# A change to a kernel

A Trainium2 kernel in raw Bass. Each change is traced through the code before it is run; then its result is given, and at the end why.

## The inputs

From the reference program:

~~~python
D_MODEL = 1024
BATCH = 1
SEQ = 1024
DEPTH = 1
GRID_W = 64
N_MEM = 256
HEAD_DIM = 64
NA_HEADS = 8
NA_WIDTH = NA_HEADS * HEAD_DIM
NA_KH = 8
NA_KW = 16
RW_HEADS = 4
RW_WIDTH = RW_HEADS * HEAD_DIM
RW_LORA_W = 64
RW_LORA_A = 64
RW_LORA_G = 128
RW_PROJ = 3 * RW_WIDTH + 2 * RW_LORA_W + 2 * RW_LORA_A + RW_LORA_G
MEM_HEADS = 4
MEM_WIDTH = MEM_HEADS * HEAD_DIM
D_MIX = NA_WIDTH + RW_WIDTH + MEM_WIDTH
P_IN = 3 * NA_WIDTH + RW_PROJ + MEM_WIDTH
MOE_GROUPS = 4
MOE_EXPERTS_PER_GROUP = 4
MOE_EXPERTS = MOE_GROUPS * MOE_EXPERTS_PER_GROUP
MOE_TOP_K = 2
MOE_D_FF = 512
MOE_BLOCK = 128
RMS_EPS = 1e-6
RW_GN_EPS = 64e-5
kernel_name = 'hybrid_natten_rwkv7_hmoe_encoder'
~~~

The reference program's inputs, by name, type and shape:

~~~text
x: float32 [1, 1024, 1024]
mem: float32 [1, 256, 1024]
attn_norm_w: float32 [1, 1024]
w_in: float32 [1, 1024, 2944]
na_q_norm_w: float32 [1, 64]
na_k_norm_w: float32 [1, 64]
na_rpb: float32 [1, 8, 15, 31]
rw_mu_prev: float32 [1, 1152]
rw_mu_next: float32 [1, 1152]
rw_w0: float32 [1, 2, 256]
rw_w2: float32 [1, 2, 64, 256]
rw_a0: float32 [1, 2, 256]
rw_a2: float32 [1, 2, 64, 256]
rw_g2: float32 [1, 128, 256]
rw_k_k: float32 [1, 256]
rw_k_a: float32 [1, 256]
rw_r_k: float32 [1, 4, 64]
rw_ln_w: float32 [1, 256]
rw_ln_b: float32 [1, 256]
mem_norm_w: float32 [1, 1024]
w_mem_kv: float32 [1, 1024, 512]
mem_q_norm_w: float32 [1, 64]
mem_k_norm_w: float32 [1, 64]
w_out: float32 [1, 1024, 1024]
ffn_norm_w: float32 [1, 1024]
moe_w_group: float32 [1, 1024, 4]
moe_b_group: float32 [1, 4]
moe_w_expert: float32 [1, 1024, 16]
moe_b_expert: float32 [1, 16]
moe_w_gate: float32 [1, 16, 1024, 512]
moe_w_up: float32 [1, 16, 1024, 512]
moe_w_down: float32 [1, 16, 512, 1024]
~~~

## The kernel

This version passes the check below. Parts that the changes do not touch are left out, as marked.

~~~python
from contextlib import ExitStack
import math
import concourse.bass as bass
from concourse import mybir
F32 = mybir.dt.float32
I32 = mybir.dt.int32
ALU = mybir.AluOpType
ACT = mybir.ActivationFunctionType
AX = mybir.AxisListType
ds = bass.ds
P = 128
D = 1024
KD = D // P
SEQ = 1024
TT = SEQ // P
NMEM = 256
HD = 64
GRID_W = 64
ROWS = SEQ // GRID_W
KH, KW = 8, 16
# ... lines 21 to 23 left out
C_Q, C_K, C_V, C_RW, C_MQ, C_ALL = 0, 4, 8, 12, 21, 23
RWC = C_MQ - C_RW
CHUNK = 64
NCH = SEQ // CHUNK
# ... lines 28 to 34 left out
DECAY = math.exp(-0.5)
# ... lines 36 to 42 left out
NPC = _n
# ... lines 44 to 54 left out
def counter(nc, stack, name):
    sem = stack.enter_context(nc.semaphore(name))
    nc.gpsimd.sem_inc(sem, ONE)
    return sem
def dma_counter(nc, stack, name):
    return stack.enter_context(nc.semaphore(name))
# ... lines 61 to 63 left out
S_R, S_K, S_V, S_LW, S_LA, S_LG = (C_RW + n for n in (0, 2, 4, 6, 7, 8))
S_BONUS = (S_R, S_R + 1)
UNITS = [(d, p) for d in range(2) for p in range(RW_PAIRS)]
HALVES = [(h, half) for h in range(2) for half in range(2)]
SIDE = 32
def step_chunk(i, d):
    return i if d == 0 else NCH - 1 - i
def norm_transpose(nc, s, src, tiles, dst, w_col, room, tag):
    with ExitStack() as c:
        xn = c.enter_context(nc.sbuf_tensor("nt_xn" + tag, [P, 2, D], F32))
        sq = c.enter_context(nc.sbuf_tensor("nt_sq" + tag, [P, D], F32))
        st = c.enter_context(nc.sbuf_tensor("nt_st" + tag, [P, 2, 4], F32))
        spare = c.enter_context(nc.sbuf_tensor("nt_spare" + tag, [P, 1], F32))
        ps = c.enter_context(nc.psum_tensor("nt_ps" + tag, [P, 2, KD, P], F32))
# ... lines 78 to 83 left out
        stored = counter(nc, c, "nt_stored" + tag)
# ... lines 85 to 140 left out
def memory_kv(nc, s):
    with ExitStack() as c:
        w = s.kv_w
        ps = c.enter_context(nc.psum_tensor("kv_ps", [P, 4, 512], F32))
# ... lines 145 to 170 left out
def bias_table(pool, s, filled, placed):
    rpb = s.inp["na_rpb"]
    row = 15 * GRID_W
    H = 2 * NA_PAIRS
# ... lines 175 to 181 left out
    for h in range(H):
        src = bass.AP(rpb.tensor, h * 15 * 31 + KW - 1 - KW // 2, [[0, 49], [31, 15], [1, KW]])
        pool.dma_start(spot(h, 8 * row, [[row + 1, 49], [GRID_W, 15], [1, KW]]), src).then_inc(placed, 16)
        n += 1
    for qc in [*range(8), *range(57, 64)]:
        cs = min(max(qc - KW // 2, 0), GRID_W - KW)
        src = bass.AP(rpb.tensor, cs - qc + KW - 1, [[15 * 31, H], [31, 15], [1, KW]])
        pool.dma_start(spot(0, qc * row + cs, [[GRID_W * row, H], [GRID_W, 15], [1, KW]]), src).then_inc(placed, 16)
        n += 1
    pool.wait_ge(placed, 16 * n)
ORDER = [S_LW, S_K, S_K + 1, S_LA, S_R, S_R + 1, S_LG, S_V, S_V + 1, *range(C_Q, C_Q + 4), *range(C_K, C_K + 4),
# ... lines 193 to 196 left out
def projection(nc, s):
    with ExitStack() as c:
        def sb(name, shape):
            return c.enter_context(nc.sbuf_tensor("pj_" + name, shape, F32))
# ... lines 201 to 207 stand in the diff
        ps = c.enter_context(nc.psum_tensor("pj_ps", [P, 2, 2, 512], F32))
        ps_n = c.enter_context(nc.psum_tensor("pj_ps_n", [P, SEQ], F32))
        ps_g = c.enter_context(nc.psum_tensor("pj_ps_g", [P, 2, 512], F32))
        loaded = [sem(f"loaded{u}") for u in range(2)]
        zeroed, filled, bias_filled, bias_placed, stored = sem("zeroed"), s.filled, s.bias_filled, s.bias_placed, s.unit_stored
        done, out0, rw_out, plain_out = (sem(n) for n in ("done", "out0", "rw_out", "plain_out"))
        squared, sum_ready, std_ready, normed, own = (sem(n) for n in ("squared", "sum", "std", "normed", "own"))
        prepared, tanh_in, sig_in = (sem(n) for n in ("prepared", "tanh_in", "sig_in"))
        round_done, taken, lora_in = (sem(n) for n in ("round_done", "taken", "lora_in"))
        kk_scaled, kk_squared, kk_rooted, kk_ready = (sem("kk_" + n) for n in ("scaled", "squared", "rooted", "ready"))
        cum_ready, exped, exped_part, scaled, kd_ready, bonus_ready, b_ready, unit_ready = (
            sem(n) for n in ("cum", "exped", "exped_part", "scaled", "kd", "bonus", "b", "unit_ready"))
        a_out, a_stored, a_in, finished, t_stored = (sem(n) for n in ("a_out", "a_stored", "a_in", "finished", "t_stored"))
# ... lines 221 to 225 left out
        dt = s.mixT[:, 3, :].rearrange("p (g j) -> p g j", j=SIDE)
        zero = s.proj[:, 0, :]
        w2, a2, g2 = (s.proj[:, 2, n * 256:(n + 1) * 256] for n in range(3))
        kk_sq = [s.proj[:, S_V + p, :] for p in range(RW_PAIRS)]
        key_sum = [s.proj[:, 3, :], s.proj[:, S_LG, :]]
        lw = [s.proj[:, C_V + d, :] for d in range(2)]
# ... lines 232 to 238 stand in the diff
        ti = [square(s.proj[:, S_LA, :]), square(spare_unit[:, SEQ:2 * SEQ])]
        tmp = s.proj[:, S_LG, :]
        tanh_lw, sig_lg = s.proj[:, S_LW, :], s.proj[:, S_LG, :]
        memory_k = s.mkT[:, :, :].rearrange("p a n -> p (a n)")
        def chunks(ap):
            return ap.rearrange("p (c t) -> p c t", t=CHUNK)
        def kk(p):
            return s.mixT[:, 6 + p, :]
        def item(t):
            if t == 1:
                return 0, memory_k, s.par("mk_w", 1)
            if FIRST_NORMED <= t < FIRST_NORMED + 10:
                n = t - FIRST_NORMED
                return 1 + n, s.proj[:, ORDER[t - 1], :], (qw[:, 0:1] if n < 4 else s.par("nak_w", 1) if n < 8 else qw[:, 1:2])
            return None
        @block.gpsimd
        def _(pool):
# ... lines 256 to 259 left out
            bias_table(pool, s, bias_filled, bias_placed)
            pool.wait_ge(filled, 16 * (NBLK - SURE))
            for p in range(RW_PAIRS):
                pool.wait_ge(kk_ready, p + 1)
# ... lines 264 to 289 stand in the diff
                    sp.wait_ge(stored[0], 32)
                sp.dma_start(dst.rearrange("p i j -> p (i j)"), s.a_dram[p]).then_inc(a_in, 16)
            def store_inverses(p):
                sp.wait_ge(finished, p + 1)
                for d, src in enumerate((ti[p], am[p])):
                    sp.dma_start(s.t_dram[p, d * 64:(d + 1) * 64], src[d * 64:(d + 1) * 64, :, :].rearrange("p i j -> p (i j)")).then_inc(t_stored, 16)
            for t, col in enumerate(ORDER):
                if t >= 2:
                    sp.wait_ge(done, 2 * (t - 1))
                sp.dma_start(w[:, t % 2, :, :], w_in[:, :, col * P:(col + 1) * P]).then_inc(loaded[t % 2], 16)
                if t == 1:
# ... lines 301 to 307 stand in the diff
            for p in range(RW_PAIRS):
                store_inverses(p)
            sp.wait_ge(t_stored, 64)
        @block.tensor
        def _(pe):
            rounds = 0
            def begin():
                nonlocal rounds
                if rounds:
                    pe.wait_ge(taken, rounds)
                rounds += 1
            def lora(lhsT, rhs):
                begin()
                for half in range(2):
                    mm = pe.matmul(ps_g[:, half, :], lhsT, rhs[:, half * 512:(half + 1) * 512], start=True, stop=True)
                mm.then_inc(round_done, 1)
            def decay(d, p):
                lora(w2[d * HD:(d + 1) * HD, p * P:(p + 1) * P], tanh_lw[d * HD:(d + 1) * HD, :])
            def rate(d, p):
                lora(a2[d * HD:(d + 1) * HD, p * P:(p + 1) * P], s.proj[d * HD:(d + 1) * HD, S_LA, :])
# ... lines 328 to 344 stand in the diff
                for k in range(8):
                    tok = slice((part * 8 + k) * CHUNK, (part * 8 + k + 1) * CHUNK)
                    for h in range(2):
                        p0, p1 = h * HD, (h + 1) * HD
                        mm = pe.matmul(ps_g[p0:p1, h, k * HD:(k + 1) * HD], s.proj[p0:p1, S_V + p, tok], s.ident[p0:p1, p0:p1], start=True, stop=True)
                mm.then_inc(round_done, 1)
            for t in range(C_ALL):
# ... lines 352 to 356 left out
                for half in range(2):
# ... lines 358 to 369 left out
                    now = 2 * t + half + 1
# ... lines 371 to 379 left out
                    if now in (9, 10):
                        rate(now - 9, 0)
                    if now == 13:
                        pe.wait_ge(cum_ready, 1)
                    if now == 14:
                        pe.wait_ge(exped, 2)
                    if now in (13, 14):
                        decay(now - 13, 1)
                    if now in (15, 16):
                        pe.wait_ge(b_ready, now - 14)
# ... lines 390 to 410 stand in the diff
                act.wait_ge(round_done, (7 if p else 1) + d)
                act.activation(lw[d].rearrange("p (a n) -> p a n", a=2), ps_g[:, :, :], ACT.Sigmoid, bias=s.par("w0", 4)[:, 2 * d + p:2 * d + p + 1])\
                    .then_inc(taken, 1)
            def rate(d, p):
                act.wait_ge(round_done, (9 if p else 5) + d)
                act.activation(a[d].rearrange("p (a n) -> p a n", a=2), ps_g[:, :, :], ACT.Sigmoid, bias=s.par("a0", 4)[:, 2 * d + p:2 * d + p + 1])\
                    .then_inc(taken, 1)
            def exponents(d, p):
# ... lines 419 to 426 stand in the diff
            def key_square(p):
                act.wait_ge(kk_scaled, p + 1)
                act.activation(kk_sq[p], kk(p), ACT.Square).then_inc(kk_squared, 1)
            def key_root(p):
# ... lines 431 to 440 stand in the diff
                o.then_inc(taken, 1)
            for t, col in enumerate(ORDER):
                if item(t) is not None:
# ... lines 444 to 450 left out
                if t == 2:
                    key_square(0)
                    exponents(0, 0)
# ... lines 454 to 462 stand in the diff
                    ln = rows.shape[1]
                    act.wait_ge(sum_ready, n + 1)
                    if n:
                        act.wait_ge(normed, n)
                    act.activation(std[:, 0:ln], ps_n[:, 0:ln], ACT.Sqrt, bias=s.eps, scale=1.0 / HD).then_inc(std_ready, 1)
                if t == 1:
                    decay(0, 0)
                if t == 4:
                    rate(0, 0)
                if t == 6:
# ... lines 473 to 484 stand in the diff
                    act.wait_ge(prepared, 1)
                    act.activation(s.proj[:, col, :], both, ACT.Copy, scale=keep[:, col - C_RW:col - C_RW + 1]).then_inc(out0, 1)
                else:
# ... lines 488 to 499 left out
                if t == 6:
                    decay(1, 1)
                    act.wait_ge(rw_out, 7)
# ... lines 503 to 514 stand in the diff
            def then(ins):
                nonlocal count
                count += 1
                ins.then_inc(own, 1)
                dve.wait_ge(own, count)
            def shifted(t):
                n = ORDER[t] - C_RW
                src, dst = ps[:, t % 2, :, :].rearrange("p a b -> p (a b)"), s.proj[:, ORDER[t], :]
                dve.wait_ge(out0, t + 1)
                then(dve.scalar_tensor_tensor(out=dst[:, 1:], in0=src[:, :-1], scalar=s.par("mu_p", RWC)[:, n:n + 1], in1=dst[:, 1:],
                                              op0=ALU.mult, op1=ALU.add))
                dve.scalar_tensor_tensor(out=dst[:, :-1], in0=src[:, 1:], scalar=s.par("mu_n", RWC)[:, n:n + 1], in1=dst[:, :-1],
                                         op0=ALU.mult, op1=ALU.add).then_inc(rw_out, 1)
            def normalise(t):
                n, rows, weight = item(t)
                ln = rows.shape[1]
                dve.wait_ge(std_ready, n + 1)
                then(dve.reciprocal(std[:, 0:ln], std[:, 0:ln]))
                dve.scalar_tensor_tensor(out=rows, in0=rows, scalar=weight, in1=std[:, 0:ln], op0=ALU.mult, op1=ALU.mult).then_inc(normed, 1)
            def scale_key(p):
                dve.wait_ge(rw_out, 2 + p)
                dve.tensor_scalar(kk(p), s.proj[:, S_K + p, :], s.par("k_k", 2)[:, p:p + 1], None, ALU.mult).then_inc(kk_scaled, 1)
            def key_direction(p):
                dve.wait_ge(taken, 3 + p)
                then(dve.tensor_scalar(kk_sq[p], kk_sq[p], 1e-12, None, ALU.max))
                then(dve.reciprocal(kk_sq[p], kk_sq[p]))
                dve.tensor_tensor(kk(p), kk(p), kk_sq[p], ALU.mult).then_inc(kk_ready, 1)
# ... lines 542 to 588 stand in the diff
            def invert_rows(p, rows):
                for i in rows:
                    tm = tmp[:, 0:i * i].rearrange("p (c j) -> p c j", j=i)
                    then(dve.tensor_tensor(tm, am[p][:, i:i + 1, 0:i].to_broadcast([P, i, i]), ti[p][:, 0:i, 0:i], ALU.mult))
                    then(dve.tensor_reduce(ti[p][:, 0:i, i], tm, AX.X, ALU.add))
            def finish(p):
                dve.tensor_copy(am[p][64:128, :, :], ti[p][64:128, :, :].rearrange("p i j -> p j i")).then_inc(finished, 1)
            for n, name in enumerate(("naq_w", "mq_w")):
                then(dve.tensor_scalar(qw[:, n:n + 1], s.par(name, 1), HD ** -0.5, None, ALU.mult))
            then(dve.tensor_tensor(keep[:, :], s.par("mu_p", RWC), s.par("mu_n", RWC), ALU.add))
            dve.tensor_scalar(keep[:, :], keep[:, :], -1.0, 1.0, ALU.mult, ALU.add).then_inc(prepared, 1)
# ... lines 600 to 608 left out
            cumulate(1, 0)
# ... lines 610 to 615 left out
            for d in range(2):
                update_key(d, 0)
            sum_keys(0)
# ... lines 619 to 659 stand in the diff
    pairs = MEM_PAIRS if memory else NA_PAIRS
    nk = NMEM if memory else KH * GRID_W
    kt = nk // P
# ... lines 663 to 666 left out
    with ExitStack() as c:
        def sb(name, shape):
            return c.enter_context(nc.sbuf_tensor(f"at{tag}_{name}", shape, F32))
        def sem(name):
            return counter(nc, c, f"at{tag}_{name}")
# ... lines 672 to 685 left out
        zeroed, q_ready, v_copied, v_turned, v_ready = (sem(n) for n in ("zeroed", "q", "vcopy", "vturn", "vready"))
        bias_in = [sem(f"bias{u}") for u in range(2)]
        scored, biased, exped, inv_sum, normed = (sem(n) for n in ("scored", "biased", "exped", "invsum", "normed"))
        turned, pt_ready, summed, stored = (sem(n) for n in ("turned", "pt", "summed", "stored"))
# ... lines 690 to 695 left out
        def lay_out(eng, j):
            for h in range(2):
                p0, p1 = h * HD, (h + 1) * HD
# ... lines 699 to 718 left out
        def _(pe):
            def body(j, i, u):
                pe.wait_ge(q_ready, j * 2 + 2 + ONE)
                def turn_values():
                    pe.wait_ge(v_copied, j + 1 + ONE)
                    for b in range(vb):
                        pe.wait_ge(v_ready, j * vb + max(b - 1, 0) + ONE)
                        for m in range(4 * b, min(4 * b + 4, nv)):
                            mm = pe.transpose(ps_v[:, b % 2, (m % 4) * P:(m % 4 + 1) * P], vst[:, m * HD:m * HD + P], s.ident)
                        mm.then_inc(v_turned, 1)
# ... lines 729 to 759 left out
        def _(dve):
# ... lines 761 to 767 left out
            def body(j, i, u):
                if not memory:
                    dve.wait_ge(bias_in[u], i * 16 + 16 + ONE)
                for r in range(G + 4):
# ... lines 772 to 785 left out
                    if r >= 4:
                        q = r - 4
                        dve.wait_ge(summed, j * G + q + 1 + ONE)
                        for h in range(2):
                            p0, p1 = h * HD, (h + 1) * HD
                            o = dve.tensor_copy(s.mixT[p0:p1, ds(j + c_mix, 1), q * HD:(q + 1) * HD],
                                                ps_o[p0:p1, q % 2, p0:p1].unsqueeze(1))
                        o.then_inc(stored, 1)
            each_pair(dve, body)
        @block.scalar
        def _(act):
            def body(j, i, u):
                if not memory:
                    act.wait_ge(v_turned, j * vb + ONE)
                    act.activation(vst[:, :].unsqueeze(1), s.proj[:, ds(j + C_V, 1), :], ACT.Copy).then_inc(v_copied, 1)
# ... lines 801 to 819 left out
def scan(nc, s):
    NU = len(UNITS)
    with ExitStack() as c:
        def sb(name, shape):
            return c.enter_context(nc.sbuf_tensor("sc_" + name, shape, F32))
        def sem(name):
# ... lines 826 to 833 stand in the diff
        lm = sb("lm", [P, NU, 512])
        btv = sb("btv", [P, NU, 256])
        wu = sb("wu", [P, NU, 4, HD])
# ... lines 837 to 843 stand in the diff
        w_sum, w_out, first_sum, first_out, low_sum, low_out, u_sum, u_out, y_sum, y_out, s_out = (
            sem(n) for n in ("w_sum", "w_out", "first_sum", "first_out", "low_sum", "low_out", "u_sum", "u_out", "y_sum", "y_out", "s_out"))
        nc.all_engine_barrier()
        block = c.enter_context(nc.Block())
        def matrix(d, h, chunk, half):
            return ((d * 2 + h) * NCH + chunk) * 2 + half
        @block.sync
# ... lines 851 to 866 stand in the diff
                if i >= 4:
                    sp.wait_ge(u_sum, NU * (i - 3))
                for q, (h, half) in enumerate(HALVES):
                    for d in range(2):
                        src = bass.AP(s.t_dram.tensor, matrix(d, h, step_chunk(i, d), half) * SIDE * SIDE,
                                      [[SIDE, SIDE], [P * SIDE * SIDE, 2], [1, SIDE]])
                        sp.dma_start(ring[q * SIDE:(q + 1) * SIDE, i % 4, 2 * d:2 * d + 2, q * SIDE:(q + 1) * SIDE], src).then_inc(ring_in[i % 4], 16)
            for i in range(NCH):
                load_units(i)
# ... lines 876 to 912 stand in the diff
                    if n == 0:
                        pe.wait_ge(ring_in[i % 4], 128 * (i // 4 + 1))
                    pe.wait_ge(w_out, at + 1)
                    pe.matmul(ps[:, n, 1, 256:320], t_inv[:, n, :], wu[:, n, 0, :], start=True, stop=True).then_inc(first_sum, 1)
                for n in range(NU):
                    at = i * NU + n
                    pe.wait_ge(first_out, at + 1)
                    pe.matmul(ps[:, n, 1, 320:384], lm[:, n, 0:P], wu[:, n, 1, :], start=True, stop=True).then_inc(low_sum, 1)
                for n in range(NU):
                    at = i * NU + n
                    pe.wait_ge(low_out, at + 1)
                    pe.matmul(ps[:, n, 1, 384:448], t_inv[:, n, :], wu[:, n, 2, :], start=True, stop=True).then_inc(u_sum, 1)
                for n, (d, p) in enumerate(UNITS):
                    at = i * NU + n
                    v = vt[:, p, step_chunk(i, d), :]
                    pe.wait_ge(u_out, at + 1)
# ... lines 929 to 935 stand in the diff
        def _(dve):
            dve.memset(st[:, :, :], 0.0).then_inc(s_out, NU)
            for i in range(NCH):
                for n, (d, p) in enumerate(UNITS):
                    at = i * NU + n
                    dve.wait_ge(prods, at + 1)
                    dve.tensor_tensor(lm[:, n, :].rearrange("p (f h c) -> p f h c", f=4, h=2),
                                      ps[:, n, 0, 0:256].rearrange("p (f c) -> p f c", f=4).unsqueeze(2).to_broadcast([P, 4, 2, HD]),
                                      s.l_mask[d].rearrange("p (f h c) -> p f h c", f=4, h=2), ALU.mult).then_inc(masked, 1)
                for n in range(NU):
                    at = i * NU + n
                    dve.wait_ge(low_sum, at + 1)
                    dve.tensor_tensor(wu[:, n, 2, :], ps[:, n, 1, 320:384], wu[:, n, 0, :], ALU.add).then_inc(low_out, 1)
                for n, (d, p) in enumerate(UNITS):
                    at, ch = i * NU + n, step_chunk(i, d)
                    dve.wait_ge(y_sum, at + 1)
                    dve.wait_ge(pre_scaled, at + 1)
                    dve.scalar_tensor_tensor(out=st[:, n, :], in0=ps[:, n, 1, 448:512], scalar=s.ec[:, n, ch:ch + 1], in1=stp[:, n, :],
                                             op0=ALU.mult, op1=ALU.add).then_inc(s_out, 1)
                    if i < NCH // 2:
                        dve.tensor_copy(yb[:, p, ch, :], ps[:, n, 0, 320:384]).then_inc(y_out, 1)
                    else:
                        dve.tensor_tensor(yb[:, p, ch, :], ps[:, n, 0, 320:384], yb[:, p, ch, :], ALU.add).then_inc(y_out, 1)
        @block.scalar
        def _(act):
            for i in range(NCH):
                for n, (d, p) in enumerate(UNITS):
                    at, ch = i * NU + n, step_chunk(i, d)
                    act.wait_ge(prods, at + 1)
                    act.activation(btv[:, n, :], ps[:, n, 1, 0:256], ACT.Copy).then_inc(sides, 1)
                    act.wait_ge(s_out, at + 1)
                    act.activation(stp[:, n, :], st[:, n, :], ACT.Copy, scale=s.ec[:, n, ch:ch + 1]).then_inc(pre_scaled, 1)
                for n in range(NU):
                    act.wait_ge(w_sum, i * NU + n + 1)
                    act.activation(wu[:, n, 0, :], ps[:, n, 0, 256:320], ACT.Copy).then_inc(w_out, 1)
                for n in range(NU):
                    act.wait_ge(first_sum, i * NU + n + 1)
                    act.activation(wu[:, n, 1, :], ps[:, n, 1, 256:320], ACT.Copy, scale=-1.0).then_inc(first_out, 1)
# ... lines 974 to 982 left out
        mm = pe.matmul(s.ps_out[:, t % 2, half * 512:(half + 1) * 512], s.mixT[:, k, t * P:(t + 1) * P],
                       s.w_out[:, k, half * 512:(half + 1) * 512], start=(k == ATTENTION[0]), stop=(k == RWKV[-1]))
    return mm
def rwkv_out(nc, s):
    with ExitStack() as c:
        def sem(name):
            return c.enter_context(nc.semaphore("ro_" + name))
        yt = c.enter_context(nc.sbuf_tensor("ro_yt", [P, RW_PAIRS, SEQ], F32))
        py = s.ps_out
        pn = c.enter_context(nc.psum_tensor("ro_pn", [P, SEQ], F32))
        pb = c.enter_context(nc.psum_tensor("ro_pb", [P, SEQ], F32))
        packed = [sem("packed0"), sem("packed1")]
        turned, stored, meaned, centred, squared, spread, rooted, bonus, with_v, steps = (
# ... lines 996 to 1001 left out
        def pack(eng, p):
            for h in range(2):
                p0, p1 = h * HD, (h + 1) * HD
# ... lines 1005 to 1052 left out
        def _(dve):
# ... lines 1054 to 1062 left out
            def finish(p, half):
                cols = slice(half * 512, (half + 1) * 512)
                n = (2 * p + half) * 3
                dve.wait_ge(rooted, p + 1)
                dve.reciprocal(root[:, p, cols], root[:, p, cols]).then_inc(steps, 1)
                dve.wait_ge(steps, n + 1)
                dve.scalar_tensor_tensor(out=yt[:, p, cols], in0=yt[:, p, cols], scalar=s.par("ln_w", 2)[:, p:p + 1],
                                         in1=root[:, p, cols], op0=ALU.mult, op1=ALU.mult).then_inc(steps, 1)
                dve.wait_ge(steps, n + 2)
                dve.wait_ge(with_v, p + 1)
                dve.scalar_tensor_tensor(out=yt[:, p, cols], in0=yt[:, p, cols], scalar=s.par("ln_b", 2)[:, p:p + 1],
                                         in1=s.proj[:, S_V + p, cols], op0=ALU.add, op1=ALU.add).then_inc(steps, 1)
                dve.wait_ge(steps, n + 3)
                dve.tensor_tensor(s.mixT[:, 4 + p, cols], yt[:, p, cols], s.mixT[:, 4 + p, cols], ALU.mult)
# ... lines 1077 to 1085 left out
def out_projection_router(nc, s):
    with ExitStack() as c:
        def sb(name, shape):
            return c.enter_context(nc.sbuf_tensor("op_" + name, shape, F32))
        def sem(name):
            return c.enter_context(nc.semaphore("op_" + name))
# ... lines 1092 to 1096 left out
        st = sb("st", [P, 2, 4])
        pt = c.enter_context(nc.psum_tensor("op_pt", [P, KD, P], F32))
# ... lines 1099 to 1187 left out
def routing(nc, s):
    with ExitStack() as c:
        def sb(name, shape, dt=F32):
            return c.enter_context(nc.sbuf_tensor("rt_" + name, shape, dt))
        def sem(name):
            return counter(nc, c, "rt_" + name)
# ... lines 1194 to 1210 left out
        ps = c.enter_context(nc.psum_tensor("rt_ps", [P, 2, 512], F32))
# ... lines 1212 to 1315 left out
def experts(nc, s):
    with ExitStack() as c:
        def sb(name, shape, dt=F32):
            return c.enter_context(nc.sbuf_tensor("ex_" + name, shape, dt))
        def sem(name):
            return counter(nc, c, "ex_" + name)
# ... lines 1322 to 1331 left out
        pt = c.enter_context(nc.psum_tensor("ex_pt", [P, 2, 512], F32))
# ... lines 1333 to 1335 left out
        py = c.enter_context(nc.psum_tensor("ex_py", [P, 2, 512], F32))
# ... lines 1337 to 1375 left out
        def _(pool):
            tok = s.tok_dram.rearrange("(b p) o -> b p o", p=P)
# ... lines 1378 to 1509 left out
def hybrid_layer(nc, inp, consts, params, out):
# ... lines 1511 to 1518 left out
    s.p_dram = dram("products", (4, NCH, P, 4 * CHUNK))
# ... lines 1520 to 1523 left out
    par = top.enter_context(nc.sbuf_tensor("par", [P, NPC], F32))
    s.par = lambda name, n: par[:, PCOL[name]:PCOL[name] + n]
    def const(name):
        return cst[:, CCOL[name]:CCOL[name] + CCOLS[name]]
    s.ident, s.pair_ones, s.ones, s.before, s.fold = (const(n) for n in ("ident", "pair_ones", "ones", "before", "fold"))
    s.eps, s.gn_eps, s.iota, s.blk128, s.token = (const(n) for n in ("eps", "gn_eps", "iota", "blk128", "token"))
    s.l_mask = [const("l_mask_f"), const("l_mask_b")]
    s.below = const("below")
    with top:
        params_in = top.enter_context(nc.semaphore("params_in"))
        s.kv_loaded = top.enter_context(nc.semaphore("kv_loaded"))
        s.filled, s.bias_filled, s.bias_placed = (top.enter_context(nc.semaphore(n)) for n in ("filled", "bias_filled", "bias_placed"))
        s.unit_stored = [top.enter_context(nc.semaphore(f"unit_stored{d}")) for d in range(2)]
# ... lines 1537 to 1545 left out
        s.proj = top.enter_context(nc.sbuf_tensor("proj", [P, C_ALL, SEQ], F32))
# ... lines 1547 to 1562 left out
        with ExitStack() as c_mix:
            scan(nc, s)
            s.w_out = c_mix.enter_context(nc.sbuf_tensor("w_out", [P, KD, D], F32))
# ... lines 1566 to 1583 left out
def constants(np):
# ... lines 1585 to 1597 left out
    for name, before in (("f", lambda a, b: a < b), ("b", lambda a, b: a > b)):
        strict, incl = same & before(i, j), same & (before(i, j) | (i == j))
# ... lines 1600 to 1607 left out
def kernel(**inputs):
# ... lines 1609 to 1630 left out
    consts, par = give("consts", constants(_np)), give("params", params)
# ... lines 1632 to 1635 left out
~~~

## The check

Each version is built for the chip and then run in the instruction-level simulator with its race detector on. The run must end, and the outputs must be finite and agree with the reference within bounds. A version can fail by a data race, a semaphore race, a deadlock, NaN or inf, wrong values, a read of memory that it has not written, or a refusal by the build. The simulator fills memory that was never written with NaN and refuses most reads of bytes that still belong to an earlier tile.

## Change 1, to the kernel above

~~~diff
--- before.py
+++ after.py
@@ -201,7 +201,7 @@
         def sem(name):
             return c.enter_context(nc.semaphore("pj_" + name))
         w = sb("w", [P, 2, KD, P])
-        unit = [sb(f"unit{d}", [P, SEQ, 4]) for d in range(2)]
+        unit = [sb(f"unit{d}", [P, NCH, 4, CHUNK]) for d in range(2)]
         qw = sb("qw", [P, 2])
         spare = sb("spare", [P, 1])
         keep = sb("keep", [P, RWC])
@@ -232,7 +232,7 @@
         a = [s.proj[:, C_V + 2 + d, :] for d in range(2)]
         cum = [s.proj[:, C_MQ + d, :] for d in range(2)]
         vt = s.proj[:, S_K:S_K + 2, :].rearrange("p n (c v) -> p n c v", v=HD)
-        spare_unit = unit[0][:, :, :].rearrange("p t f -> p (t f)")
+        spare_unit = unit[0][:, :, :, :].rearrange("p c f t -> p (c f t)")
         def square(ap):
             return ap.rearrange("p (i j) -> p i j", j=SIDE)
         am = [square(s.proj[:, S_LW, :]), square(spare_unit[:, 0:SEQ])]
@@ -264,26 +264,26 @@
                 for d in range(2):
                     pool.wait_ge(taken, (9 if p else 5) + d)
                     if p:
-                        pool.wait_ge(round_done, 12 + 2 * d)
+                        pool.wait_ge(round_done, 11 + d)
                         pool.wait_ge(stored[d], 16)
-                    pool.tensor_tensor(unit[d][:, :, 2], kk(p), a[d], ALU.mult).then_inc(b_ready, 1)
+                    pool.tensor_tensor(unit[d][:, :, 2, :], chunks(kk(p)), chunks(a[d]), ALU.mult).then_inc(b_ready, 1)
                 for d in range(2):
                     j = 2 * p + d
                     pool.wait_ge(b_ready, j + 1)
                     pool.wait_ge(exped, j + 1)
                     pool.wait_ge(bonus_ready, p + 1)
                     for f in (2, 3):
-                        pool.tensor_tensor(unit[d][:, :, f], unit[d][:, :, f], cum[d], ALU.mult).then_inc(unit_ready, 1)
+                        pool.tensor_tensor(unit[d][:, :, f, :], unit[d][:, :, f, :], chunks(cum[d]), ALU.mult).then_inc(unit_ready, 1)
                     pool.wait_ge(unit_ready, 2 * j + 2)
                     pool.wait_ge(scaled, 2 * j + 2)
-                    pool.dma_start(s.p_dram[2 * d + p].rearrange("c p k -> p c k"), unit[d][:, :, :].rearrange("p (c t) f -> p c (t f)", t=CHUNK))\
+                    pool.dma_start(s.p_dram[2 * d + p].rearrange("c p k -> p c k"), unit[d][:, :, :, :].rearrange("p c f t -> p c (f t)"))\
                         .then_inc(stored[d], 16)
             for d in range(2):
                 pool.wait_ge(stored[d], 32)
         @block.sync
         def _(sp):
             def through_dram(p, dst):
-                sp.wait_ge(a_out, 16 * (p + 1))
+                sp.wait_ge(a_out, 8 * (p + 1))
                 sp.dma_start(bass.AP(s.a_dram.tensor, p * P * SIDE * SIDE, [[SIDE, P], [4 * SIDE * SIDE, 32], [1, SIDE]]), dt).then_inc(a_stored, 16)
                 sp.wait_ge(a_stored, 16 * (p + 1))
                 if p:
@@ -301,7 +301,7 @@
                     sp.dma_start(w2, s.inp["rw_w2"].rearrange("d k n -> (d k) n")).then_inc(lora_in, 16)
                     sp.dma_start(a2, s.inp["rw_a2"].rearrange("d k n -> (d k) n")).then_inc(lora_in, 16)
                     sp.dma_start(g2, s.inp["rw_g2"]).then_inc(lora_in, 16)
-                if t == 12:
+                if t == 10:
                     through_dram(0, am[0])
                 if t == 18:
                     through_dram(1, am[1])
@@ -328,17 +328,18 @@
             def key_sums(p):
                 pe.wait_ge(kk_squared, p + 1)
                 lora(s.pair_ones, kk_sq[p])
-            def couplings(d, p, part):
+            def couplings(d, p):
                 j = 2 * p + d
                 pe.wait_ge(unit_ready, 2 * j + 2)
                 pe.wait_ge(scaled, 2 * j + 2)
                 begin()
-                for k in range(4):
-                    tok = slice((part * 4 + k) * P, (part * 4 + k + 1) * P)
+                left, right = (0, 2) if d == 0 else (2, 0)
+                for ch in range(NCH):
+                    q0, q1 = ch % 2 * CHUNK, (ch % 2 + 1) * CHUNK
                     for h in range(2):
                         p0, p1 = h * HD, (h + 1) * HD
-                        left, right = (0, 2) if d == 0 else (2, 0)
-                        mm = pe.matmul(ps_g[:, h, k * P:(k + 1) * P], unit[d][p0:p1, tok, left], unit[d][p0:p1, tok, right], start=True, stop=True)
+                        mm = pe.matmul(ps_g[q0:q1, h, ch // 2 * CHUNK:(ch // 2 + 1) * CHUNK], unit[d][p0:p1, ch, left, :], unit[d][p0:p1, ch, right, :],
+                                       start=True, stop=True)
                 mm.then_inc(round_done, 1)
             def turn_values(p, part):
                 begin()
@@ -390,21 +391,17 @@
                         pe.wait_ge(kd_ready, now - 14)
                         rate(now - 15, 1)
                     if now in (17, 18):
-                        couplings(0, 0, now - 17)
+                        couplings(now - 17, 0)
+                    if now == 19:
+                        pe.wait_ge(sig_in, 1)
                     if now in (19, 20):
-                        couplings(1, 0, now - 19)
-                    if now == 21:
-                        pe.wait_ge(sig_in, 1)
+                        lora(g2[:, (now - 19) * P:(now - 18) * P], sig_lg)
                     if now in (21, 22):
-                        lora(g2[:, (now - 21) * P:(now - 20) * P], sig_lg)
-                    if now in (23, 24):
-                        turn_values(0, now - 23)
-                    if now in (31, 32):
-                        couplings(0, 1, now - 31)
-                    if now in (33, 34):
-                        couplings(1, 1, now - 33)
-                    if now in (35, 36):
-                        turn_values(1, now - 35)
+                        turn_values(0, now - 21)
+                    if now in (32, 33):
+                        couplings(now - 32, 1)
+                    if now in (34, 35):
+                        turn_values(1, now - 34)
         @block.scalar
         def _(act):
             def decay(d, p):
@@ -419,8 +416,8 @@
                 n = 2 * d + p
                 act.wait_ge(cum_ready, 2 * p + d + 1)
                 incl = lw[d] if d else cum[d]
-                act.activation(unit[d][:, :, 0], unit[d][:, :, 0], ACT.Exp, scale=-DECAY)
-                act.activation(unit[d][:, :, 1], incl, ACT.Exp, scale=-DECAY)
+                act.activation(unit[d][:, :, 0, :], unit[d][:, :, 0, :], ACT.Exp, scale=-DECAY)
+                act.activation(unit[d][:, :, 1, :], chunks(incl), ACT.Exp, scale=-DECAY)
                 act.activation(s.ec[:, n, :], chunks(cum[d])[:, :, CHUNK - 1], ACT.Exp, scale=-DECAY).then_inc(exped_part, 1)
                 act.wait_ge(exped_part, 2 * p + d + 1)
                 act.activation(cum[d], incl, ACT.Exp, scale=DECAY).then_inc(exped, 1)
@@ -431,10 +428,10 @@
                 act.wait_ge(round_done, 3 + p)
                 act.activation(kk_sq[p].rearrange("p (a n) -> p a n", a=2), ps_g[:, :, :], ACT.Sqrt).then_inc(taken, 1)
             def gate(p):
-                act.wait_ge(round_done, 15 + p)
+                act.wait_ge(round_done, 13 + p)
                 act.activation(s.mixT[:, 4 + p, :].rearrange("p (a n) -> p a n", a=2), ps_g[:, :, :], ACT.Copy).then_inc(taken, 1)
             def values(p, part):
-                act.wait_ge(round_done, (23 if p else 17) + part)
+                act.wait_ge(round_done, (19 if p else 15) + part)
                 for h in range(2):
                     p0, p1 = h * HD, (h + 1) * HD
                     o = act.activation(vt[p0:p1, p, part * 8:(part + 1) * 8, :].rearrange("p c v -> p (c v)"), ps_g[p0:p1, h, :], ACT.Copy)
@@ -454,9 +451,9 @@
                 if t == 3:
                     key_square(1)
                     exponents(1, 0)
+                if t == 10:
+                    exponents(0, 1)
                 if t == 11:
-                    exponents(0, 1)
-                if t == 12:
                     exponents(1, 1)
                 if item(t) is not None:
                     n, rows, _ = item(t)
@@ -473,12 +470,12 @@
                     decay(0, 1)
                 if t == 7:
                     rate(0, 1)
+                if t == 9:
+                    gate(0)
                 if t == 10:
-                    gate(0)
-                if t == 11:
                     values(0, 0)
                 if t == 17:
-                    values(1, 0)
+                    values(1, 1)
                 act.wait_ge(done, 2 * t + 2)
                 both = ps[:, t % 2, :, :].rearrange("p a b -> p (a b)")
                 if t < RW_TILES:
@@ -503,12 +500,12 @@
                     act.activation(sig_lg, sig_lg, ACT.Sigmoid).then_inc(sig_in, 1)
                 if t == 7:
                     rate(1, 1)
+                if t == 9:
+                    gate(1)
                 if t == 10:
-                    gate(1)
-                if t == 11:
                     values(0, 1)
-                if t == 17:
-                    values(1, 1)
+                if t == 16:
+                    values(1, 0)
         @block.vector
         def _(dve):
             count = 0
@@ -542,47 +539,49 @@
             def cumulate(d, p):
                 dve.wait_ge(taken, (7 if p else 1) + d)
                 if p:
-                    dve.wait_ge(round_done, 12 + 2 * d)
+                    dve.wait_ge(round_done, 11 + d)
                     dve.wait_ge(stored[d], 16)
                 then(dve.tensor_tensor_scan(cum[d], go, lw[d], 0.0, ALU.mult, ALU.add))
                 if d == 0:
-                    dve.tensor_tensor(unit[d][:, :, 0], cum[d], lw[d], ALU.subtract).then_inc(cum_ready, 1)
+                    dve.tensor_tensor(unit[d][:, :, 0, :], chunks(cum[d]), chunks(lw[d]), ALU.subtract).then_inc(cum_ready, 1)
                 else:
                     total = chunks(cum[d])[:, :, CHUNK - 1:CHUNK].to_broadcast([P, NCH, CHUNK])
-                    then(dve.tensor_tensor(unit[d][:, :, 0].rearrange("p (c t) -> p c t", t=CHUNK), total, chunks(cum[d]), ALU.subtract))
-                    dve.tensor_tensor(lw[d], unit[d][:, :, 0], lw[d], ALU.add).then_inc(cum_ready, 1)
+                    then(dve.tensor_tensor(unit[d][:, :, 0, :], total, chunks(cum[d]), ALU.subtract))
+                    dve.tensor_tensor(chunks(lw[d]), unit[d][:, :, 0, :], chunks(lw[d]), ALU.add).then_inc(cum_ready, 1)
             def scale_products(d, p):
                 dve.wait_ge(exped, 2 * p + d + 1)
                 dve.wait_ge(kk_ready, p + 1)
                 dve.wait_ge(rw_out, 5 + p)
-                dve.tensor_tensor(unit[d][:, :, 0], unit[d][:, :, 0], kk(p), ALU.mult).then_inc(scaled, 1)
-                dve.tensor_tensor(unit[d][:, :, 1], unit[d][:, :, 1], s.proj[:, S_R + p, :], ALU.mult).then_inc(scaled, 1)
+                dve.tensor_tensor(unit[d][:, :, 0, :], unit[d][:, :, 0, :], chunks(kk(p)), ALU.mult).then_inc(scaled, 1)
+                dve.tensor_tensor(unit[d][:, :, 1, :], unit[d][:, :, 1, :], chunks(s.proj[:, S_R + p, :]), ALU.mult).then_inc(scaled, 1)
             def update_key(d, p):
                 dve.wait_ge(taken, (9 if p else 5) + d)
-                then(dve.tensor_scalar(unit[d][:, :, 3], a[d], 1.0, s.par("k_a", 2)[:, p:p + 1], ALU.subtract, ALU.mult))
-                dve.scalar_tensor_tensor(out=unit[d][:, :, 3], in0=unit[d][:, :, 3], scalar=1.0, in1=s.proj[:, S_K + p, :],
+                then(dve.tensor_scalar(unit[d][:, :, 3, :], chunks(a[d]), 1.0, s.par("k_a", 2)[:, p:p + 1], ALU.subtract, ALU.mult))
+                dve.scalar_tensor_tensor(out=unit[d][:, :, 3, :], in0=unit[d][:, :, 3, :], scalar=1.0, in1=chunks(s.proj[:, S_K + p, :]),
                                          op0=ALU.add, op1=ALU.mult).then_inc(kd_ready, 1)
             def sum_keys(p):
                 dve.wait_ge(kd_ready, 2 * p + 2)
                 dve.wait_ge(scaled, 4 * p + 4)
-                then(dve.tensor_tensor(key_sum[p], unit[0][:, :, 3], unit[1][:, :, 3], ALU.add))
+                then(dve.tensor_tensor(chunks(key_sum[p]), unit[0][:, :, 3, :], unit[1][:, :, 3, :], ALU.add))
                 dve.scalar_tensor_tensor(out=s.proj[:, S_R + p, :], in0=key_sum[p], scalar=s.par("r_k", 2)[:, p:p + 1],
                                          in1=s.proj[:, S_R + p, :], op0=ALU.mult, op1=ALU.mult).then_inc(bonus_ready, 1)
-            def mask(d, p, part):
-                rounds = (18 if p else 10) + 2 * d + part
-                dve.wait_ge(round_done, rounds + 1)
-                if p and d == 0 and part == 0:
+            def mask(d, p):
+                dve.wait_ge(round_done, (17 if p else 11) + d)
+                if p and d == 0:
                     dve.wait_ge(a_stored, 16)
                 for q in range(4):
                     p0, p1 = q * SIDE, (q + 1) * SIDE
-                    out = dt[p0:p1, d * 16:(d + 1) * 16, :].rearrange("p (h k) j -> p h k j", h=2)[:, :, part * 4:(part + 1) * 4, :]
-                    src = ps_g[p0:p1, :, :].rearrange("p h (k c) -> p h k c", c=P)[:, :, :, p0:p1]
-                    below = s.below[p0:p1, :].unsqueeze(1).unsqueeze(1).to_broadcast([SIDE, 2, 4, SIDE])
+                    out = dt[p0:p1, d * 16:(d + 1) * 16, :].rearrange("p (h k) j -> p h k j", h=2)
+                    src = ps_g[p0:p1, :, :].rearrange("p h (k c) -> p h k c", c=CHUNK)[:, :, :, q % 2 * SIDE:(q % 2 + 1) * SIDE]
+                    below = s.below[p0:p1, :].unsqueeze(1).unsqueeze(1).to_broadcast([SIDE, 2, 8, SIDE])
                     dve.tensor_tensor(out, src, below, ALU.mult).then_inc(a_out, 1)
-                dve.wait_ge(a_out, 16 * p + 8 * d + 4 * part + 4)
+                dve.wait_ge(a_out, 8 * p + 4 * d + 4)
                 dve.sem_inc(taken, 1)
             def identity(p):
                 flat = ti[p].rearrange("p i j -> p (i j)")
+                dve.wait_ge(round_done, 14)
+                if p:
+                    dve.wait_ge(stored[0], 32)
                 then(dve.memset(flat, 0.0))
                 then(dve.memset(flat[:, 0:SIDE * SIDE:SIDE + 1], 1.0))
                 dve.wait_ge(a_in, 16 * (p + 1))
@@ -619,41 +618,39 @@
             shifted(5)
             shifted(6)
             shifted(7)
-            mask(0, 0, 0)
+            mask(0, 0)
+            cumulate(0, 1)
+            mask(1, 0)
             shifted(8)
-            mask(0, 0, 1)
-            mask(1, 0, 0)
-            mask(1, 0, 1)
-            cumulate(0, 1)
+            cumulate(1, 1)
+            identity(0)
+            invert_rows(0, range(1, 14))
             normalise(10)
-            cumulate(1, 1)
-            normalise(11)
             scale_products(0, 1)
             update_key(0, 1)
-            normalise(12)
+            normalise(11)
             scale_products(1, 1)
             update_key(1, 1)
             sum_keys(1)
-            identity(0)
+            normalise(12)
+            invert_rows(0, range(14, 19))
             normalise(13)
-            invert_rows(0, range(1, 12))
+            invert_rows(0, range(19, 23))
             normalise(14)
-            invert_rows(0, range(12, 17))
+            invert_rows(0, range(23, 27))
             normalise(15)
-            mask(0, 1, 0)
-            mask(0, 1, 1)
+            invert_rows(0, range(27, 30))
             normalise(16)
-            mask(1, 1, 0)
-            mask(1, 1, 1)
+            mask(0, 1)
+            mask(1, 1)
+            invert_rows(0, range(30, 32))
+            finish(0)
             normalise(17)
-            invert_rows(0, range(17, 21))
             normalise(18)
-            invert_rows(0, range(21, 25))
+            identity(1)
+            invert_rows(1, range(1, 17))
             normalise(19)
-            invert_rows(0, range(25, 32))
-            finish(0)
-            identity(1)
-            invert_rows(1, range(1, 32))
+            invert_rows(1, range(17, 32))
             finish(1)
 def attention(nc, s, memory):
     tag = "m" if memory else "n"
@@ -826,8 +823,8 @@
             return c.enter_context(nc.semaphore("sc_" + name))
         def tiles(first, count):
             return s.proj[:, first:first + count, :].rearrange("p a t -> p (a t)")
-        bd = tiles(4, 6).rearrange("p (u n h c) -> p u n h c", u=3, n=NU, h=2)
-        kr = sb("kr", [P, 3, NU, 4 * CHUNK])
+        bd = tiles(4, 4).rearrange("p (u n f c) -> p u n f c", u=2, n=NU, f=4)
+        unit = tiles(8, 3).rearrange("p (u n f t) -> p u n f t", u=3, n=NU, f=4)
         ring = tiles(S_LG, 2).rearrange("p (u n c) -> p u n c", u=4, n=NU)
         vt = s.proj[:, S_K:S_K + 2, :].rearrange("p n (c v) -> p n c v", v=HD)
         yb = s.proj[:, S_LW:S_LW + 2, :].rearrange("p n (c v) -> p n c v", v=HD)
@@ -837,7 +834,7 @@
         st = sb("st", [P, NU, HD])
         stp = sb("stp", [P, NU, HD])
         ps = c.enter_context(nc.psum_tensor("sc_ps", [P, NU, 2, 512], F32))
-        ring_zeroed, bd_zeroed = sem("ring_zeroed"), sem("bd_zeroed")
+        ring_zeroed, bd_zeroed, packed = sem("ring_zeroed"), sem("bd_zeroed"), sem("packed")
         ring_in = [sem(f"ring_in{u}") for u in range(4)]
         unit_in = [sem(f"unit_in{u}") for u in range(3)]
         prods, masked, sides, pre_scaled = (sem(n) for n in ("products", "masked", "sides", "pre_scaled"))
@@ -851,16 +848,11 @@
         def _(sp):
             def load_units(i):
                 if i >= 3:
-                    sp.wait_ge(y_sum, NU * (i - 2))
+                    sp.wait_ge(prods, NU * (i - 2))
                 for d in range(2):
-                    at = (2 * d * NCH + step_chunk(i, d)) * P * 4 * CHUNK
-                    pair = [NCH * P * 4 * CHUNK, 2]
-                    for h in range(2):
-                        src = bass.AP(s.p_dram.tensor, at + h * HD * 4 * CHUNK, [[4 * CHUNK, HD], pair, [1, 4 * CHUNK]])
-                        sp.dma_start(bd[h * HD:(h + 1) * HD, i % 3, 2 * d:2 * d + 2, h, :], src)\
-                          .then_inc(unit_in[i % 3], 16)
-                    src = bass.AP(s.p_dram.tensor, at, [[4 * CHUNK, P], pair, [1, 4 * CHUNK]])
-                    sp.dma_start(kr[:, i % 3, 2 * d:2 * d + 2, :], src).then_inc(unit_in[i % 3], 16)
+                    src = bass.AP(s.p_dram.tensor, (2 * d * NCH + step_chunk(i, d)) * P * 4 * CHUNK,
+                                  [[4 * CHUNK, P], [NCH * P * 4 * CHUNK, 2], [1, 4 * CHUNK]])
+                    sp.dma_start(unit[:, i % 3, 2 * d:2 * d + 2, :, :].rearrange("p n f t -> p n (f t)"), src).then_inc(unit_in[i % 3], 16)
             def load_inverses(i):
                 if i == 0:
                     sp.wait_ge(ring_zeroed, 1)
@@ -876,37 +868,40 @@
                 load_inverses(i)
         @block.gpsimd
         def _(pool):
+            for u in range(2):
+                pool.memset(bd[:, u, :, :, :], 0.0).then_inc(bd_zeroed, 1)
             pool.memset(ring, 0.0).then_inc(ring_zeroed, 1)
+            pool.wait_ge(bd_zeroed, 2)
             pool.wait_ge(ring_zeroed, 1)
-            for u in range(3):
-                for h in range(2):
-                    pool.memset(bd[h * HD:(h + 1) * HD, u, :, 1 - h, :], 0.0).then_inc(bd_zeroed, 1)
-                    pool.wait_ge(bd_zeroed, 2 * u + h + 1)
+            for i in range(NCH):
+                pool.wait_ge(unit_in[i % 3], 32 * (i // 3 + 1))
+                for n in range(NU):
+                    if i >= 2:
+                        pool.wait_ge(y_sum, (i - 2) * NU + n + 1)
+                    for h in range(2):
+                        p0, p1 = h * HD, (h + 1) * HD
+                        pool.tensor_copy(bd[p0:p1, i % 2, n, :, p0:p1], unit[p0:p1, i % 3, n, :, :]).then_inc(packed, 1)
+            pool.wait_ge(packed, 2 * NU * NCH)
             pool.memset(both_directions(s), 0.0)
         @block.tensor
         def _(pe):
             for i in range(NCH):
-                t_inv = ring[:, i % 4]
-                def block_diagonal(n, f):
-                    return bd[:, i % 3, n, :, :].rearrange("p h (t f) -> p f (h t)", f=4)[:, f, :]
+                b, t_inv = bd[:, i % 2], ring[:, i % 4]
                 for n, (d, p) in enumerate(UNITS):
                     at = i * NU + n
-                    if n == 0:
-                        pe.wait_ge(unit_in[i % 3], 96 * (i // 3 + 1))
-                        if i < 3:
-                            pe.wait_ge(bd_zeroed, 2 * i + 2)
+                    pe.wait_ge(packed, 2 * (at + 1))
                     if i:
                         pe.wait_ge(y_out, at - NU + 1)
-                    key_read = kr[:, i % 3, n, :].rearrange("p (t f) -> p f t", f=4)[:, 0:2, :]
-                    pe.matmul(ps[:, n, 0, 0:128].rearrange("p (f t) -> p f t", f=2), block_diagonal(n, 2), key_read, start=True, stop=True)
-                    pe.matmul(ps[:, n, 0, 128:256].rearrange("p (f t) -> p f t", f=2), block_diagonal(n, 3), key_read, start=True, stop=True)
-                    pe.transpose(ps[:, n, 1, 0:P], block_diagonal(n, 2), s.ident)
-                    pe.transpose(ps[:, n, 1, P:2 * P], block_diagonal(n, 3), s.ident).then_inc(prods, 1)
+                    key_read = unit[:, i % 3, n, 0:2, :]
+                    pe.matmul(ps[:, n, 0, 0:128].rearrange("p (f t) -> p f t", f=2), b[:, n, 2, :], key_read, start=True, stop=True)
+                    pe.matmul(ps[:, n, 0, 128:256].rearrange("p (f t) -> p f t", f=2), b[:, n, 3, :], key_read, start=True, stop=True)
+                    pe.transpose(ps[:, n, 1, 0:P], b[:, n, 2, :], s.ident)
+                    pe.transpose(ps[:, n, 1, P:2 * P], b[:, n, 3, :], s.ident).then_inc(prods, 1)
                 for n, (d, p) in enumerate(UNITS):
                     at = i * NU + n
                     pe.wait_ge(masked, at + 1)
                     pe.wait_ge(s_out, at + 1)
-                    pe.matmul(ps[:, n, 0, 256:320], block_diagonal(n, 0), st[:, n, :], start=True, stop=False)
+                    pe.matmul(ps[:, n, 0, 256:320], b[:, n, 0, :], st[:, n, :], start=True, stop=False)
                     pe.matmul(ps[:, n, 0, 256:320], lm[:, n, 256:384], vt[:, p, step_chunk(i, d), :], start=False, stop=True).then_inc(w_sum, 1)
                 for n in range(NU):
                     at = i * NU + n
@@ -929,7 +924,7 @@
                     pe.wait_ge(sides, at + 1)
                     pe.matmul(ps[:, n, 1, 448:512], btv[:, n, 0:P], wu[:, n, 3, :], start=True, stop=False)
                     pe.matmul(ps[:, n, 1, 448:512], btv[:, n, P:2 * P], v, start=False, stop=True)
-                    pe.matmul(ps[:, n, 0, 320:384], block_diagonal(n, 1), st[:, n, :], start=True, stop=False)
+                    pe.matmul(ps[:, n, 0, 320:384], b[:, n, 1, :], st[:, n, :], start=True, stop=False)
                     pe.matmul(ps[:, n, 0, 320:384], lm[:, n, P:2 * P], wu[:, n, 3, :], start=False, stop=False)
                     pe.matmul(ps[:, n, 0, 320:384], lm[:, n, 384:512], v, start=False, stop=True).then_inc(y_sum, 1)
         @block.vector
~~~

### Trace

1. Hunks in order.
   - `unit[d]`: [P, SEQ, 4] becomes [P, NCH, 4, CHUNK]; `spare_unit` follows.
   - Pool: new views, `round_done` 11+d.
   - SP: `a_out` 8(p+1), `through_dram(0)` at t=10.
   - PE: `couplings` per chunk; new `now` table.
   - ACT: renumbered `round_done` waits, `exponents`/`gate`/`values` moved.
   - DVE: `mask`, `identity`, call order.
   - Scan: `kr` goes; `bd` = proj 4..7, `unit` = proj 8..10, `packed`; Pool packs the block diagonals.

2. Rounds. Rounds 1..10 stay (decay, key sums, rate, decay, rate). Now 17,18 give couplings 11,12; 19,20 gate 13,14; 21,22 values 15,16; 32,33 couplings 17,18; 34,35 values 19,20. ACT waits `13 + p`, `(19 if p else 15) + part`; DVE waits `(17 if p else 11) + d`. All agree. `taken` rises once per round, and `begin` holds the next round, so its order is fixed across ACT and DVE.

3. ACT order for round 19 against 20: the `if t == 16` call of `values(1, 0)` sits after that trip's done wait; `values(1, 1)` sits in trip 17 before it. Part 0 is first, as PE issues at now 34 then 35.

4. Couplings on PSUM. ch=0 writes partitions 0:64, columns 0:64; ch=1 writes 64:128, the same columns; ch=15 writes 64:128, columns 448:512. Can two row tiles meet in one bank? Bank is `h`, and row tile is `p0 = h * HD`, so bank h has only row tile h. Every matmul has start and stop, so clearing bits costs nothing. Operands share start partition p0; the output starts at 0 or 64.

5. `mask`: q=2 reads partitions 64:96 (odd chunks), columns 0:32 of each 64; q=3 reads columns 32:64. These are the diagonal 32-blocks. Source, output and `below` are [32,2,8,32]; k = ch//2 matches the former pair index. Increments: 4 per call, 8 per p; SP waits 8, 16, and the DVE waits 4, 8, 12, 16. `mask(0,1)` waits `a_stored` 16, so it cannot meet SP's wait for 8 early or overwrite `dt`.

6. Reuse of `unit[d]` for p=1. `cumulate` waits `round_done` 11+d (couplings (d,0)) and `stored[d]` 16; Pool waits the same. ACT's exponents follow `cum_ready`. For the inverses, `am[1]` and `ti[1]` lie in unit[0]: SP waits `stored[0]` 32 and `identity(1)` now does too; `mask` has seen round 17. Covered.

7. `identity(0)` is earlier. `ti[0]` is S_LA, last read in round 10; `tmp` is S_LG, read by the gate in 13 and 14. `dve.wait_ge(round_done, 14)` covers both. `sum_keys(1)` uses S_LG between row groups on the same DVE, with `then` after each write. Row ranges join: 1-14-19-23-27-30-32, and 1-17-32.

8. Deadlock, first half. At t=8 PE needs `mask(0,0)` before round 12; DVE reaches it after `shifted(7)`. `cumulate(0,1)` between the masks needs `stored[0]` 16, from Pool, whose `scaled` and `bonus_ready` come from p=0 work already called. SP stops after load 10 for `a_out` 8; `mask(1,0)` needs only now 18. `identity(0)` needs round 14 at now 20, whose `taken` 13 is ACT's `gate(0)` at t=9. PE at t=10 needs `shifted(8)`, called before `identity(0)`. ACT's `exponents(0,1)` at t=10 needs `cum_ready` 3, `exponents(1,1)` 4; both cumulates precede `identity(0)`. `sum_keys(1)` precedes now 32 by DVE order after `normalise(11)`.

9. Deadlock, second half. At now 33 (t=16, half 0) round 18 needs `taken` 17 from `mask(0,1)`, which follows `normalise(16)`. That needs ACT's square root in trip 16, and so PE's key-norm sum for item 16. If that sum were issued in half 1, PE would stand before it: a cycle. The sum's lines are left out, though they stand above the printed rounds of `now`; in half 0 no cycle arises. The printed lines show none. After that, round 19 waits `taken` 18 from `mask(1,1)`, and ACT takes it late in t=16. SP at t=18 waits `a_out` 16, by then reachable, with load 18 already issued.

10. Overwrites by moved work. `values(0,·)` writes S_K: its last reader, `update_key(·,0)`, gave `kd_ready`, waited on before round 9. `values(1,·)` writes S_K+1 after round 19, hence after `unit_ready` 8 and `bonus_ready` 2. g2 in proj 2 is read at t=9, before a C_Q tile replaces it at t=11.

11. DRAM layout. Products are stored as (f t) per chunk; scan loads runs of 256 and views them as f=4, t=64. The base `(2 * d * NCH + ch) * P * 256` with pair stride NCH·P·256 matches `p_dram[2 * d + p]`.

12. Scan sizes. bd: 2·4·4·128 = 4096 = four tiles; unit: 3·4·4·64 = 3072 = three tiles. Ring is proj 20,21; yb 18,19; vt 14,15. No overlap. Proj 10 is newly taken; proj 4..9 were reused before, so attention's K and V are past, and the barrier precedes.

13. Scan ordering. i=0: Pool waits `bd_zeroed` 2, `unit_in[0]` 32, then copies; PE waits `packed` 2, 4, 6, 8. i=2, n=0: slot 0 waits `y_sum` 1, whose matmul follows PE's last read of `b[:, 0, 1, :]`. i=3: the load waits `prods` 4, after Pool's packing and PE's `key_read` of slot 0. i=15: `unit_in[0]` 192, `y_sum` 53..56, `packed` up to 128. Does anything wait in a ring? Pool is at most two chunks ahead and every wait names an earlier chunk. Off-diagonal halves are zeroed once and only diagonals are rewritten.

14. Pool's final memset of `both_directions(s)` has moved behind packing. Its region is left out; the earlier version wrote it while scan used proj 4..9, so the only overlap that could matter is one with proj 10. The printed lines do not show one. Pool touches SBUF only. Removing `kr` frees 12288 bytes per partition.

15. Weighing: counts, layouts and reuse waits close. The riskiest new access is Pool's packing into a two-slot `bd`, closed by `pool.wait_ge(y_sum, (i - 2) * NU + n + 1)`. The remaining doubts are the unprinted place of the norm sum and the unprinted memset region. The version is expected to pass.

Verdict before the run: it passes the check (chance of passing: 75 in 100).

### Result

The version passed the check. It also gave the right result on a Trainium2 chip.

## Why change 1 passed

A near version failed with a data race:

~~~text
RaceCondition: Single-core race (core 0)
WRITE(pj_unit0) without proper synchronization with prior op READ(pj_unit0) that updates unit_stored0 to 32, but this WRITE only waited on unit_stored0 >= 16. The prior op is SDMA packets on SWDGE queue 0 (qPoolDynamic) engines 0,1,2,3,4,5,6,7,8,9,10,11,12,13,14,15 (#48 on engine 0).
Prior Instruction I-597 :  PL DMACopy wait:S[pj_scaled]>=6 out=[dt.float32@products_set+524288:[[256, 128], [32768, 16], [1, 256]]] in=[dt.float32@pj_unit0_set:[[4096, 128], [256, 16], [1, 256]]] queue=qPoolDynamic mode=Copy oob_is_err=True cce_op=AluOpType.bypass single_packet=False ant_dge_precooked=False  update:S[unit_stored0]+=16
[cut]
~~~

From that version to this one:

~~~diff
--- before.py
+++ after.py
@@ -581,4 +581,6 @@
                 flat = ti[p].rearrange("p i j -> p (i j)")
                 dve.wait_ge(round_done, 14)
+                if p:
+                    dve.wait_ge(stored[0], 32)
                 then(dve.memset(flat, 0.0))
                 then(dve.memset(flat[:, 0:SIDE * SIDE:SIDE + 1], 1.0))
@@ -645,6 +647,6 @@
             finish(0)
             normalise(17)
+            normalise(18)
             identity(1)
-            normalise(18)
             invert_rows(1, range(1, 17))
             normalise(19)
@@ -871,4 +873,5 @@
             pool.memset(ring, 0.0).then_inc(ring_zeroed, 1)
             pool.wait_ge(bd_zeroed, 2)
+            pool.wait_ge(ring_zeroed, 1)
             for i in range(NCH):
                 pool.wait_ge(unit_in[i % 3], 32 * (i // 3 + 1))
@@ -879,4 +882,5 @@
                         p0, p1 = h * HD, (h + 1) * HD
                         pool.tensor_copy(bd[p0:p1, i % 2, n, :, p0:p1], unit[p0:p1, i % 3, n, :, :]).then_inc(packed, 1)
+            pool.wait_ge(packed, 2 * NU * NCH)
             pool.memset(both_directions(s), 0.0)
         @block.tensor
~~~

The riskiest place is the reuse of `unit[0]`. Its storage also holds `am[1]` and `ti[1]`, while Pool's `pool.dma_start(s.p_dram[2 * d + p]...)` for d=0, p=1 still reads it. `cumulate(0, 1)` only waits `stored[0]` for 16, which is the p=0 store. `identity(1)` writes `ti[1]` with memsets ahead of its `a_in` wait, so its new `dve.wait_ge(stored[0], 32)` is what orders those writes after the p=1 store.

The near version lacks that line. Its message names the reader: I-597 with output offset 524288, which is 16·128·256 and so slot 1 (d=0, p=1), and `pj_scaled` >= 6. The write had "only waited on unit_stored0 >= 16". The writer is not printed; it is likely the first memset of `identity(1)`.

The old kernel had no such wait either, but ran `identity(1)` after `normalise(19)`. There SP waits `stored[0]` for 32 at t=18 before loading tile 19, which likely ordered DVE indirectly; PE's load wait is left out. The change moves `identity(1)` ahead of `normalise(19)`, so that chain no longer covers it. The deciding rule is in the message and the code: a wait on the last reader's semaphore covers that reader only at the count that it raises.

The trace in hindsight. Step 6 decided it: it found that `am[1]` and `ti[1]` lie in `unit[0]` and named the wait for 32 in `identity(1)`. Step 15 instead called Pool's packing the riskiest access; the near run points to `unit[0]`.

Step 10 is false in "gave `kd_ready`, waited on before round 9": only the count 1 is awaited there, and the count 2 of `update_key(1, 0)` is awaited before round 10. Round 15 still follows both.

Step 13 is too broad in "every wait names an earlier chunk": Pool's `unit_in` wait and PE's `packed` wait name the same chunk. The waits on `y_sum` in Pool and on `prods` in SP, which free a slot, do name an earlier one.

Steps 9 and 14 left open the place of the norm sum and the region of `both_directions(s)`; the pass shows neither a deadlock nor a race there.

To carry over. When a write into reused storage moves earlier, find the last DMA that reads those bytes and check that the writer is ordered after that DMA's completion, by its own wait or through another engine's, not only after an earlier one's. An indirect order through another engine's later loads may have been the only protection.
